# A change to a kernel

A Trainium2 kernel in Tile for eight cores. Each change is traced through the code before it is run; then its result is given, and at the end why.

## The inputs

From the reference program:

~~~python
D_MODEL = 1024
BATCH = 1
SEQ = 1024
DEPTH = 1
HEAD_DIM = 64
N_HEADS_A = 8
N_KV_A = 2
GQA_GROUP = N_HEADS_A // N_KV_A
N_HEADS_B = 8
WIDTH_A = N_HEADS_A * HEAD_DIM
WIDTH_B = N_HEADS_B * HEAD_DIM
KV_WIDTH_A = N_KV_A * HEAD_DIM
IN_WIDTH = WIDTH_A + 2 * KV_WIDTH_A + 3 * WIDTH_B
D_FF = 2816
CONV_WIDTH = 3
GRID_W = 64
ROPE_THETA = 10000.0
ROPE_AXIS_DIM = HEAD_DIM // 2
Q_BLOCK = 128
DIL_BLOCK = 64
DILATED_PATTERNS = ((128, 1), (512, 4), (2048, 16))
NORM_EPS = 1e-6
NEG_INF = -1e30
kernel_name = "hybrid_gqa_axialrope_dilated_alibi_convffn"
_drawn_inputs = setup_float32
def setup_float32(seed: int = 0) -> dict:
    key = jax.random.key(0)
    ks = jax.random.split(key, 16)
    f32 = jnp.float32
    def gain(k, n):
        return 1.0 + 0.05 * jax.random.normal(k, (n,), f32)
    return {
        "x": jax.random.normal(ks[0], (BATCH, SEQ, D_MODEL), f32),
        "norm1_g": gain(ks[1], D_MODEL),
        "w_in": jax.random.normal(ks[2], (D_MODEL, IN_WIDTH), f32) * D_MODEL ** -0.5,
        "qa_norm_g": gain(ks[3], HEAD_DIM),
        "ka_norm_g": gain(ks[4], HEAD_DIM),
        "qb_norm_g": gain(ks[5], HEAD_DIM),
        "kb_norm_g": gain(ks[6], HEAD_DIM),
        "outa_norm_g": gain(ks[7], WIDTH_A),
        "outb_norm_g": gain(ks[8], WIDTH_B),
        "w_out": jax.random.normal(ks[9], (WIDTH_A + WIDTH_B, D_MODEL), f32) * (WIDTH_A + WIDTH_B) ** -0.5,
        "norm2_g": gain(ks[10], D_MODEL),
        "w_up": jax.random.normal(ks[11], (D_MODEL, 2 * D_FF), f32) * D_MODEL ** -0.5,
        "conv_w": jax.random.normal(ks[12], (CONV_WIDTH, 2 * D_FF), f32) * CONV_WIDTH ** -0.5,
        "conv_b": 0.02 * jax.random.normal(ks[13], (2 * D_FF,), f32),
        "w_down": jax.random.normal(ks[14], (D_FF, D_MODEL), f32) * D_FF ** -0.5,
    }
def setup_float32(seed=0):
    import zlib
    import numpy as np
    out = dict(_drawn_inputs(seed))
    spreads = {}
    factors = {'conv_b': 4.717}
    for name, (base, spread) in spreads.items():
        noise = np.random.default_rng([zlib.crc32(name.encode()), seed]).standard_normal(out[name].shape)
        drawn = base * np.exp(spread * noise) if base else spread * noise
        out[name] = __import__('jax').numpy.asarray(drawn.astype(out[name].dtype))
    for name, factor in factors.items():
        out[name] = (out[name] * factor).astype(out[name].dtype)
    return out
def setup_inputs():
    return {k: jnp.asarray(v).astype(jnp.bfloat16) for k, v in setup_float32(0).items()}
~~~

## The kernel

This version passes the check below. Parts that the changes do not touch are left out, as marked.

~~~python
import contextlib
import numpy as np
import concourse.bass as bass
from concourse import mybir
BF = mybir.dt.bfloat16
F32 = mybir.dt.float32
I32 = mybir.dt.int32
A = mybir.AluOpType
AF = mybir.ActivationFunctionType
AX = mybir.AxisListType
ET = mybir.EngineType
EPS = 1e-6
NEG = -1e30
LIMIT = 0x41A00000
GRP = [list(range(8))]
def input_shard_spec():
    return {}
def _bf16(a):
    return np.ascontiguousarray(a.astype(mybir.dt.np(BF)))
def _tables():
    rows = 1024 // 64
    row = np.repeat(np.arange(rows, dtype=np.float32), 64)
    col = np.tile(np.arange(64, dtype=np.float32), rows)
# ... lines 24 to 26 left out
    C = np.concatenate([cr, cr, cc, cc], 1)
    S = np.concatenate([-sr, sr, -sc, sc], 1)
# ... lines 29 to 42 left out
def kernel(tc, ins, outs):
    nc = tc.nc
    V, S, G, T = nc.vector, nc.scalar, nc.gpsimd, nc.tensor
# ... lines 46 to 50 left out
    es = contextlib.ExitStack()
    def sbp(st, name, side="left", bufs=1):
        return st.enter_context(tc.sbuf_pool(name=name, bufs=bufs, side=side, reuse_waits="tile"))
    def psp(st, name, side="left", bufs=1):
        return st.enter_context(tc.psum_pool(name=name, bufs=bufs, side=side, reuse_waits="tile"))
    with es:
        cst = sbp(es, "cst")
        wts = sbp(es, "wts")
        ident = cst.tile([128, 128], BF, name="ident")
        vecT = cst.tile([128, 4, 44], F32, name="vecT")
        taps = cst.tile([128, 11, 4, 3, 33], BF, name="taps")
        gT = cst.tile([128, 3, 8], F32, name="gT")
        blk = cst.tile([128, 128], BF, name="blk")
        onesD = cst.tile([128, 128], BF, name="onesD")
        epsc = cst.tile([128, 1], F32, name="epsc")
        send = [cst.tile([128, 8, 66 + 2 * h], BF, name=f"send{h}") for h in range(2)]
        recv = [cst.tile([128, 8, 66 + 2 * h], BF, name=f"recv{h}") for h in range(2)]
        xown = [cst.tile([128, 8, 66 + 2 * h], BF, name=f"xown{h}") for h in range(2)]
        wout = wts.tile([128, 8, 1024], BF, name="wout")
        wup = [wts.tile([128, 8, 2, 256], BF, name=f"wup{i}") for i in range(11)]
        ea = contextlib.ExitStack()
        att = sbp(ea, "att", "right")
        pap = sbp(ea, "pap", "right", 3)
        eb = contextlib.ExitStack()
        p1 = sbp(eb, "p1")
        wk = sbp(eb, "wk", bufs=2)
        vec = att.tile([44, 4, 128], BF, name="vec")
        vg = att.tile([8, 3, 128], BF, name="vg")
        gq = p1.tile([128, 4, 64], BF, name="gq")
        gr = p1.tile([1, 4, 64], BF, name="gr")
        x_sb = p1.tile([128, 8, 1024], BF, name="x_sb")
        w_sb = p1.tile([128, 8, 6, 64], BF, name="w_sb")
        tab = p1.tile([128, 2, 8, 64], BF, name="tab")
        xT = p1.tile([128, 8, 1028], BF, name="xT")
        ropeC = p1.tile([128, 8, 2, 64], BF, name="ropeC")
        ropeS = p1.tile([128, 8, 2, 64], BF, name="ropeS")
        gsw = p1.tile([128, 2, 64], BF, name="gsw")
        ebt = att.tile([128, 640], BF, name="ebt")
        bias = att.tile([128, 640], BF, name="bias")
        def loadx(t0, n=1):
            nc.sync.dma_start(
                out=x_sb[:, t0 : t0 + n, :],
                in_=ins["x"][0, 128 * t0 : 128 * (t0 + n), :].rearrange("(t p) d -> p t d", p=128),
            )
        loadx(0)
        S.dma_start(out=ident[:], in_=d_id[:])
        S.dma_start(out=vg[0:8, 0, :], in_=ins["norm1_g"].rearrange("(j p) -> j p", p=128))
        for n, g in enumerate(["qa_norm_g", "qb_norm_g", "ka_norm_g", "kb_norm_g"]):
            S.dma_start(out=gr[:, n, :], in_=ins[g][:].rearrange("(o d) -> o d", o=1))
        S.preload_act_table_set("natural_log_exp_and_others")
        pid = nc.sync.partition_id()
        pidv = nc.vector.partition_id()
        wi = ins["w_in"]
        wqb = wi[:, 768:2304].rearrange("(k p) (i c) -> p k i c", p=128, i=3)
        wkv = wi[:, 512:768].rearrange("(k p) (i c) -> p k i c", p=128, i=2)
        wqa = wi[:, 0:512].rearrange("(k p) c -> p k c", p=128)
        for kk in range(2):
            ks = slice(4 * kk, 4 * kk + 4)
            nc.sync.dma_start(out=w_sb[:, ks, 0, :], in_=wqa[:, ks, bass.ds(pid * 64, 64)])
            for i in range(3):
                nc.sync.dma_start(out=w_sb[:, ks, 1 + 2 * i, :], in_=wqb[:, ks, i, bass.ds(pid * 64, 64)])
            for i in range(2):
                nc.sync.dma_start(out=w_sb[:, ks, 2 + 2 * i, :], in_=wkv[:, ks, i, bass.ds((pid // 4) * 64, 64)])
            if kk == 0:
                loadx(1)
        nc.sync.dma_start(out=tab[:], in_=d_cs[:])
        for t in range(2, 8):
            loadx(t)
        nc.sync.dma_start(out=ebt[:], in_=d_exp[bass.ds(pid, 1), :, :].rearrange("o p f -> (o p) f"))
        nc.sync.dma_start(out=bias[:], in_=d_bias[bass.ds(pid, 1), :, :].rearrange("o p f -> (o p) f"))
        wo = ins["w_out"].rearrange("(two r p) n -> two p r n", two=2, p=64)
        for r in range(8):
            for two in range(2):
                nc.sync.dma_start(out=wout[64 * two : 64 * two + 64, r, :], in_=wo[two, :, r, :])
        wu = ins["w_up"].rearrange("(k p) (g n) -> g p k n", p=128, g=2)
        for i in range(11):
            for g in range(2):
# ... lines 128 to 137 left out
        with ea:
            cc = ec.enter_context(tc.collective(replica_groups=GRP, shared_outs=[recv[0][:], recv[1][:]], sems=2))
            qTA = att.tile([128, 1024], BF, name="qTA")
            kTA = att.tile([128, 1024], BF, name="kTA")
            qTB = att.tile([128, 1024], BF, name="qTB")
            kTB = att.tile([128, 1024], BF, name="kTB")
            vv = att.tile([128, 8, 4, 64], BF, name="vv")
            vB4 = att.tile([128, 8, 128], BF, name="vB4")
            msx = p1.tile([128, 8], F32, name="msx")
            cab = att.tile([128, 2], F32, name="cab")
            cmx = att.tile([128, 1], F32, name="cmx")
            gab = p1.tile([128, 4, 64], F32, name="gab")
            gmx = p1.tile([128, 4], F32, name="gmx")
            gB = p1.tile([128, 64], BF, name="gB")
            gBT = att.tile([128, 1], F32, name="gBT")
# ... lines 153 to 155 left out
            for t in (qTA, qTB):
                V.memset(t[64:128, :], 0.0)
            G.dma_start(out=vg[0:8, 1, :], in_=ins["norm2_g"].rearrange("(j p) -> j p", p=128))
            G.dma_start(out=vg[0:8, 2, 0:64], in_=ins["outa_norm_g"].rearrange("(j p) -> j p", p=64))
            G.dma_start(out=vg[0:8, 2, 64:128], in_=ins["outb_norm_g"].rearrange("(j p) -> j p", p=64))
            G.dma_start(out=vec[0:44, 0:3, :], in_=ins["conv_w"].rearrange("w (j p) -> j w p", p=128))
            G.dma_start(out=vec[0:44, 3, :], in_=ins["conv_b"].rearrange("(j p) -> j p", p=128))
            for h in range(2):
                G.memset(send[h][:], 0.0)
            G.memset(vv[:, :, 1:3, :], 1.0)
            G.memset(vB4[:, :, 0:64], 1.0)
            G.memset(xT[:, :, 0:2], 0.0)
            G.memset(xT[:, :, 1026:1028], 0.0)
            man = lambda *e: tc.manual_schedule(engines=set(e))
            two = psp(es, "two", bufs=2)
            big = psp(ea, "big", "right", 2)
            po = psp(ea, "po", "right", 1)
            def bank():
                return two.tile([128, 512], F32, name="pt", tag="pt")
            def bankb():
                return two.tile([128, 8, 128], BF, name="ptb", tag="pt")
            def pair():
                return big.tile([128, 2, 512], F32, name="ps", tag="ps")
            def small(src, rows, n):
                ps = bankb()
                for s in range(n):
                    T.transpose(ps[:, s, 0:rows], src[0:rows, s, :], ident[0:rows, 0:rows])
                return ps[:, 0:n, 0:rows]
            def warm(n):
                ps = bank()
                for _ in range(n):
                    T.matmul(ps[:], ident[:], x_sb[:, 0, 0:512], start=True, stop=True)
            kr = kTB[:].rearrange("d (m r) -> d r m", r=4)
            qr = qTB[:].rearrange("d (m r) -> d r m", r=4)
            WIN = [
# ... lines 191 to 193 left out
            mx = att.tile([128, 24], F32, name="mx")
            mxb = att.tile([128, 24], BF, name="mxb")
            rc = att.tile([128, 2, 512], F32, name="rc")
            rcb = [rc[:, i, :].bitcast(BF).rearrange("p (a b) -> p a b", a=2) for i in range(2)]
            rb = rc[0:1].rearrange("p a b -> p (a b)")
            def span(h, t):
                lo, hi = max(128 * t - 64, 512 * h, 0), min(128 * t + 192, 512 * h + 512)
                return lo, hi, lo - 128 * t + 64
            class Attention:
                def __init__(self, h, slow, o=None):
                    self.h, self.slow, self.o, self.P = h, slow, o, {}
                    self.nB = 0
                    self.steps = [("a", 0), ("a", 1), ("a", 2), ("b1", 0), ("b2", 0), ("a", 3)]
                    if h:
                        self.steps = [("b1", 0), ("b2", 0), ("a", 0), ("a", 1), ("a", 2), ("a", 3)]
                def scores(self, n):
                    kind, i = self.steps[n]
                    h, slow, q0 = self.h, self.slow, 512 * self.h
                    ps = pair()
                    if slow:
                        P = rcb[n % 2]
                    else:
                        P = pap.tile([128, 2, 512], BF, name="P", tag="P")
                    self.P[n] = P
                    f = lambda ap: ap.rearrange("p a b -> p (a b)")
                    if kind == "a":
                        for u in range(2):
                            t = 2 * i + u
                            T.matmul(ps[:, u, :], kTA[:, 128 * t : 128 * t + 128], qTA[:, q0 : q0 + 512], start=True, stop=True)
                        S.activation(P[:], ps[:], AF.Exp)
                    elif kind == "b1":
                        for t, bk, off in WIN[h]:
                            lo, hi, e0 = span(h, t)
                            o = ps[:, bk, off : off + hi - lo]
                            T.matmul(o, kTB[:, 128 * t : 128 * t + 128], qTB[:, lo:hi], start=True, stop=not slow)
                            if slow:
                                T.matmul(o, ident[:], bias[:, e0 : e0 + hi - lo], start=False, stop=True)
                        S.activation(f(P[:])[:, 0:960], f(ps[:])[:, 0:960], AF.Exp)
                        if not slow:
                            V.tensor_tensor(
                                P[:, 0].rearrange("p (a b) -> p a b", a=2),
                                P[:, 0].rearrange("p (a b) -> p a b", a=2),
                                ebt[:, 0:256].unsqueeze(1).to_broadcast([128, 2, 256]),
                                A.mult,
                            )
                            for t, bk, off in WIN[h][2:]:
                                lo, hi, e0 = span(h, t)
                                o = P[:, bk, off : off + hi - lo]
                                V.tensor_tensor(o, o, ebt[:, e0 : e0 + hi - lo], A.mult)
                    else:
                        e0 = 256 + 128 * (1 - h)
                        for r in range(4):
                            for a in range(2):
                                o = ps[:, r // 2, 256 * (r % 2) + 128 * a : 256 * (r % 2) + 128 * a + 128]
                                T.matmul(
                                    o, kr[:, r, 128 * a : 128 * a + 128], qr[:, r, 128 * h : 128 * h + 128], start=True, stop=not slow
                                )
                                if slow:
                                    T.matmul(o, ident[:], bias[:, e0 + 128 * a : e0 + 128 * a + 128], start=False, stop=True)
                        S.activation(P[:], ps[:], AF.Exp)
                        if not slow:
                            g = lambda ap: ap.rearrange("p b (r c) -> p (b r) c", r=2)
                            V.tensor_tensor(g(P[:]), g(P[:]), ebt[:, e0 : e0 + 256].unsqueeze(1).to_broadcast([128, 4, 256]), A.mult)
                def to_b(self, out, lhsT, rhs):
                    self.nB += 1
                    T.matmul(out, lhsT, rhs, start=(self.nB == 1), stop=(self.nB == 13), skip_group_check=True)
                def values(self, n):
                    if self.o is None:
                        self.o = [po.tile([128, 512], F32, name=f"o{i}", tag=f"o{i}") for i in range(2)]
                    oA, oB = self.o
                    kind, i = self.steps[n]
                    h, q0, P = self.h, 512 * self.h, self.P.pop(n)
                    f = lambda ap: ap.rearrange("p a d -> p (a d)")
                    if kind == "a":
                        for u in range(2):
                            t = 2 * i + u
                            T.matmul(oA[:], f(vv[:, t, 0:2, :]), P[:, u, :], start=(t == 0), stop=(t == 7))
                    elif kind == "b1":
                        for t, bk, off in WIN[h]:
                            lo, hi, _e = span(h, t)
                            self.to_b(oB[:, lo - q0 : hi - q0], f(vv[:, t, 2:4, :]), P[:, bk, off : off + hi - lo])
                    else:
                        ov = oB[:].rearrange("p (m r) -> p r m", r=4)
                        for r in range(4):
                            for a in range(2):
                                c = 256 * (r % 2) + 128 * a
                                self.to_b(ov[:, r, :], vB4[:, 2 * r + a, :], P[:, r // 2, c : c + 128])
                def all(self):
                    for n in range(6):
                        self.scores(n)
                        if n > 1:
                            self.values(n - 2)
                    self.values(4)
                    self.values(5)
            psP, qns, psTs, chain = {}, {}, {}, {}
            def turn(t):
                psT = psTs[t] = bankb()
                for k in range(8):
                    T.transpose(psT[:, k, :], x_sb[:, t, 128 * k : 128 * k + 128], ident[:])
                V.tensor_copy(xT[:, :, 2 + 128 * t : 130 + 128 * t], psT[:])
            def sqx(t):
                scr = wk.tile([128, 1024], BF, name="scr")
                S.activation(scr[:], x_sb[:, t, :], AF.Square, accum_out=msx[:, t : t + 1])
            def project(t, k0=0, k1=8):
                if t % 2 == 0 and k0 == 0:
                    psP[t // 2] = pair()
                for k in range(k0, k1):
                    T.matmul(
                        psP[t // 2][:, t % 2, 0:384],
                        xT[:, k, 2 + 128 * t : 130 + 128 * t],
                        w_sb[:, k].rearrange("p i c -> p (i c)"),
                        start=(k == 0),
                        stop=(k == 7),
                    )
            def norms1(tp):
                t0 = 2 * tp
                ps = psP[tp]
                mm = wk.tile([128, 2, 5], F32, name="mm")
                e2 = wk.tile([128, 2], F32, name="e2")
                m4 = wk.tile([128, 2, 4], F32, name="m4")
                sq = wk.tile([128, 2, 256], BF, name="sq")
                r5 = wk.tile([128, 2, 5], F32, name="r5")
                S.activation(sq[:], ps[:, :, 0:256], AF.Square)
                V.tensor_scalar(mm[:, :, 4], msx[:, t0 : t0 + 2], 1.0 / 1024, EPS, A.mult, A.add)
                V.tensor_scalar(e2[:], msx[:, t0 : t0 + 2], EPS / 1024, EPS * EPS, A.mult, A.add)
                V.tensor_reduce(m4[:], sq[:].rearrange("p t (h d) -> p t h d", d=64), AX.X, A.add)
                V.scalar_tensor_tensor(
                    mm[:, :, 0:4], m4[:], 1.0 / 64, e2[:].unsqueeze(2).to_broadcast([128, 2, 4]), A.mult, A.add
                )
                chain[tp] = (mm, r5)
            def norms2(tp):
                t0 = 2 * tp
                ps = psP[tp]
                mm, r5 = chain[tp]
                S.activation(mm[:], mm[:], AF.Ln)
                S.activation(r5[:], mm[:], AF.Exp, scale=-0.5)
                qn = qns[tp] = wk.tile([128, 2, 2, 2, 64], BF, name="qn")
                V.tensor_tensor(
                    qn[:].rearrange("p u n a d -> p u (n a) d"),
                    ps[:, :, 0:256].rearrange("p u (h d) -> p u h d", d=64),
                    r5[:, :, 0:4].unsqueeze(3).to_broadcast([128, 2, 4, 64]),
                    A.mult,
                )
                t1 = wk.tile([128, 4, 64], BF, name="t1")
                qa = qn[:, :, :, 0, :].rearrange("p u n d -> p (u n) d")
                (V if tp == 3 else G).tensor_tensor(t1[:], qa, ropeC[:, t0 : t0 + 2].rearrange("p u n d -> p (u n) d"), A.mult)
                V.tensor_tensor(
                    vv[:, t0 : t0 + 2, 0:4:3, :],
                    ps[:, :, 256:384].rearrange("p u (h d) -> p u h d", d=64),
                    r5[:, :, 4:5].unsqueeze(3).to_broadcast([128, 2, 2, 64]),
                    A.mult,
                )
                chain[tp] = t1
            def norms3(tp):
                t0 = 2 * tp
                t1, qn = chain[tp], qns[tp]
                qa = qn[:, :, :, 0, :].rearrange("p u n d -> p (u n) d")
                t2 = wk.tile([128, 4, 64], BF, name="t2")
                hv = lambda ap: ap.rearrange("p u (b h i) -> p u b h i", b=2, h=2)
                for h in range(2):
                    V.tensor_tensor(
                        hv(t2[:])[:, :, :, h, :],
                        hv(qa)[:, :, :, 1 - h, :],
                        hv(ropeS[:, t0 : t0 + 2].rearrange("p u n d -> p (u n) d"))[:, :, :, h, :],
                        A.mult,
                    )
                V.tensor_tensor(qa, t1[:], t2[:], A.add)
            def rotate(tp):
                qn = qns[tp]
                psq = bankb().rearrange("p (n u) c -> p n u c", n=4)
                for u in range(2):
                    for n in range(2):
                        T.transpose(psq[:, n, u, :], qn[:, u, n].rearrange("p a d -> p (a d)"), ident[:])
                cs = slice(256 * tp, 256 * tp + 256)
                V.tensor_copy(qTA[0:64, cs], psq[0:64, 0].rearrange("p t c -> p (t c)"))
                V.tensor_copy(kTA[0:64, cs], psq[0:64, 1].rearrange("p t c -> p (t c)"))
                S.copy(qTB[0:64, cs], psq[64:128, 0].rearrange("p t c -> p (t c)"))
                S.mul(kTB[0:64, cs], psq[64:128, 1].rearrange("p t c -> p (t c)"), gBT[64:128, 0:1])
            def scale_w(E, k):
                w = w_sb[:, k].rearrange("p i c -> p (i c)")
                if E is S:
                    S.mul(w, w, gT[:, 0, k : k + 1])
                else:
                    E.tensor_scalar(w, w, gT[:, 0, k : k + 1], None, A.mult)
            with man(ET.PE, ET.Activation, ET.DVE):
                pg = bank()
                T.matmul(pg[:, 0:256], onesD[0:1, :], gr[:].rearrange("o n d -> o (n d)"), start=True, stop=True)
                V.tensor_copy(gT[:, 0:1, :], small(vg[:, 0:1, :], 8, 1))
                pgv = pg[:, 0:256].rearrange("p (n d) -> p n d", d=64)
                V.tensor_scalar(gq[:, 0:2, :], pgv[:, 0:2, :], 128.0, None, A.mult)
                V.tensor_scalar(gq[:, 2:4, :], pgv[:, 2:4, :], 1024.0, None, A.mult)
                sqx(0)
                turn(0)
                warm(6)
                V.tensor_tensor(gB[:], gq[:, 1, :], gq[:, 3, :], A.mult)
                V.scalar_tensor_tensor(gab[:], gq[:], -1.0, gq[:], A.mult, A.max)
                V.tensor_reduce(gmx[:], gab[:], AX.X, A.max)
                V.scalar_tensor_tensor(cab[:], gmx[:, 0:2], 64 * 1.02, gmx[:, 2:4], A.mult, A.mult)
                V.tensor_reduce(cmx[:], cab[:], AX.X, A.max)
                V.tensor_scalar(cab[:], cab[:], -1.0, None, A.mult)
                for k in range(4):
                    scale_w(V, k)
                turn(1)
                project(0, 0, 4)
                ps = bankb()
                T.transpose(ps[0:64, 0, :], gB[:], ident[:])
                V.tensor_copy(gBT[64:128, :], ps[0:64, 0, 0:1])
                gv = gq[:].rearrange("p (n two) d -> p n two d", two=2)[:, :, 0, :]
                sw = lambda ap: ap.rearrange("p n (b h i) -> p (n b) h i", b=2, h=2)
                for h in range(2):
                    V.tensor_copy(
                        sw(gsw[:])[:, :, h, :],
                        gq[:].rearrange("p (n two) (b h i) -> p n two b h i", two=2, b=2, h=2)[:, :, 0, :, 1 - h, :],
                    )
                sqx(1)
                warm(3)
                for k in range(4, 8):
                    scale_w(V if k % 2 else S, k)
                project(0, 4, 8)
                turn(2)
                project(1)
                turn(3)
                for n in range(2):
                    G.tensor_tensor(ropeC[:, :, n, :], tab[:, 0], gv[:, n : n + 1, :].to_broadcast([128, 8, 64]), A.mult)
                norms1(0)
                for n in range(2):
                    V.tensor_tensor(ropeS[:, :, n, :], tab[:, 1], gsw[:, n : n + 1, :].to_broadcast([128, 8, 64]), A.mult)
                sqx(2)
                norms2(0)
                sqx(3)
                for p in range(1, 4):
                    project(2 * p)
                    if p < 3:
                        turn(2 * p + 2)
                    else:
                        for kT, qT, i in ((kTA, qTA, 0), (kTB, qTB, 1)):
                            V.tensor_scalar(qT[64:65, :], kT[64:65, :], cab[64:65, i : i + 1], None, A.mult)
                        att0 = Attention(0, False)
                        att0.scores(0)
                    norms3(p - 1)
                    project(2 * p + 1)
                    if p < 3:
                        turn(2 * p + 3)
                    norms1(p)
                    rotate(p - 1)
                    if p < 3:
                        sqx(2 * p + 2)
                    norms2(p)
                    if p < 3:
                        sqx(2 * p + 3)
                att0.scores(1)
                norms3(3)
                att0.scores(2)
                att0.values(0)
                rotate(3)
                att0.scores(3)
                att0.values(1)
                for h in range(2):
                    V.tensor_copy(xown[h][:], xT[:, :, bass.ds(pidv * 64 + 512 * h, 66 + 2 * h)])
                creg = nc.values_load(
                    cmx[0:1, 0:1].bitcast(I32),
                    engines=[ET.PE, ET.Activation, ET.DVE],
                    skip_runtime_bounds_check_because="only compared with a constant",
                )
            eb.close()
            dr = ea.enter_context(tc.tile_pool(name="dr", bufs=1, space=bass.MemoryType.DRAM))
            dvb = dr.tile([1024, 64], BF, name="dvb")
            for a in range(2):
                G.dma_start(
                    out=dvb[512 * a : 512 * a + 512, :].rearrange("(t p) d -> p t d", p=128),
                    in_=vv[:, 4 * a : 4 * a + 4, 3, :],
                )
                G.dma_start(
                    out=vB4[:].rearrange("p (r a) d -> p a r d", a=2)[:, a, :, 64:128],
                    in_=dvb[512 * a : 512 * a + 512, :].rearrange("(p r) d -> p r d", r=4),
                )
            ffl = sbp(es, "ffl")
            wdn = ffl.tile([128, 22, 1024], BF, name="wdn")
            wd = ins["w_down"].rearrange("(j p) n -> p j n", p=128)
            for j in range(22):
                for c in range(2):
                    nc.sync.dma_start(out=wdn[:, j, 512 * c : 512 * c + 512], in_=wd[:, j, 512 * c : 512 * c + 512])
            NT = [64, 66]
            NW = [66, 68]
            x1 = [ffl.tile([128, 8, 66 + 2 * h], BF, name=f"x1{h}") for h in range(2)]
            hT = [ffl.tile([128, 8, 66 + 2 * h], BF, name=f"hT{h}") for h in range(2)]
            sq1 = ffl.tile([128, 8, 68], BF, name="sq1")
            xg = ffl.tile([128, 8, 68], BF, name="xg")
            mixn = ffl.tile([128, 8, 68], BF, name="mixn")
            rr = [ffl.tile([128, 68], BF, name=f"rr{i}") for i in range(2)]
            rf = ffl.tile([128, 68], F32, name="rf")
            def rstd(h, ps, out):
                W = NW[h]
                S.activation(rf[:, 0:W], ps[:, 0:W], AF.Ln, bias=epsc[:])
                S.activation(out[:, 0:W], rf[:, 0:W], AF.Exp, scale=-0.5)
            def gain(k):
                return lambda n: gT[:, k, :].unsqueeze(2).to_broadcast([128, 8, n])
            def tail1(h):
                W = NW[h]
                rv = recv[h][:, :, 0:W]
                E = G if h else V
                V.tensor_tensor(sq1[:, :, 0:W], rv, rv, A.mult)
                E.tensor_tensor(xg[:, :, 0:W], rv, gain(2)(W), A.mult)
                ps = bank()
                for k in range(8):
                    T.matmul(ps[:, 0:W], blk[:], sq1[:, k, 0:W], start=(k == 0), stop=(k == 7))
                rstd(h, ps, rr[0])
                V.tensor_tensor(mixn[:, :, 0:W], xg[:, :, 0:W], rr[0][:, 0:W].unsqueeze(1).to_broadcast([128, 8, W]), A.mult)
            def tail2(h, m0):
                W = NW[h]
                px = bank()
                pv = px[:, 0 : 4 * W].rearrange("p (m w) -> p m w", m=4)
                for i in range(4):
                    m = m0 + i
                    for k in range(8):
                        T.matmul(pv[:, i, :], wout[:, k, 128 * m : 128 * m + 128], mixn[:, k, 0:W], start=(k == 0), stop=(k == 7))
                V.tensor_tensor(x1[h][:, m0 : m0 + 4, 0:W], pv, xown[h][:, m0 : m0 + 4, 0:W], A.add)
                xv = x1[h][:, m0 : m0 + 4, 0:W]
                V.tensor_tensor(sq1[:, m0 : m0 + 4, 0:W], xv, xv, A.mult)
                (G if h else V).tensor_tensor(
                    xg[:, m0 : m0 + 4, 0:W], xv, gT[:, 1, m0 : m0 + 4].unsqueeze(2).to_broadcast([128, 4, W]), A.mult
                )
            def tail3(h):
                W = NW[h]
                ps = bank()
                for k in range(8):
                    T.matmul(ps[:, 0:W], onesD[:], sq1[:, k, 0:W], start=(k == 0), stop=(k == 7))
                rstd(h, ps, rr[1])
                V.tensor_tensor(hT[h][:, :, 0:W], xg[:, :, 0:W], rr[1][:, 0:W].unsqueeze(1).to_broadcast([128, 8, W]), A.mult)
            def maxima():
                for t in range(8):
# ... lines 525 to 534 left out
                    T.matmul(pb[:, 0, 0:n], qTB[0:64, 128 * t : 128 * t + 128], kTB[0:64, lo:hi], start=True, stop=False)
                    T.matmul(pb[:, 0, 0:n], ident[:], bias[:, e0 : e0 + n], start=False, stop=True)
                    r, a = t // 2, t % 2
                    T.matmul(pb[:, 1, 0:256], qr[0:64, r, 128 * a : 128 * a + 128], kr[0:64, r, :], start=True, stop=False)
                    for b in range(2):
                        i = 1 - (b - a)
                        T.matmul(
                            pb[:, 1, 128 * b : 128 * b + 128],
                            ident[:],
                            bias[:, 256 + 128 * i : 384 + 128 * i],
                            start=False,
                            stop=True,
                        )
                    V.reduce_max(mx[:, 8 + t : 9 + t], pb[:, 0, 0:n], AX.X)
# ... lines 549 to 551 left out
                for i in range(3):
                    pr = pair()
                    row = pr[0:1].rearrange("p a b -> p (a b)")
                    for t in range(8):
                        T.matmul(row[:, 128 * t : 128 * t + 128], mxb[:, 8 * i + t : 8 * i + t + 1], ident[:], start=True, stop=True)
                    if i == 0:
                        S.mul(qTA[64:65, :], row, -1.0)
                    elif i == 1:
                        S.copy(rb, row)
                    else:
                        rv = rb.rearrange("o (m r) -> o r m", r=4)
                        V.tensor_tensor(rv, rv, row.rearrange("o (r m) -> o r m", r=4), A.max)
                        S.mul(qTB[64:65, :], rb, -1.0)
            def divide(h, o, which):
                ol, oo = ((64, 0), (0, 64))[which]
                dst = rc[oo : oo + 64, which, :]
                S.activation(dst, o[which][ol : ol + 64, :], AF.Ln)
                S.activation(dst, dst, AF.Exp, scale=-1.0)
                V.tensor_tensor(
                    send[h][oo : oo + 64, :, 2:66],
                    o[which][oo : oo + 64, :].rearrange("p (t c) -> p t c", c=64),
                    dst.rearrange("p (t c) -> p t c", c=64),
                    A.mult,
                )
            def halo(h):
                s = send[h]
                V.tensor_copy(s[:, 1:8, 0:2], s[:, 0:7, 64:66])
                if h:
                    V.tensor_copy(s[:, 0, 0:2], send[0][:, 7, 64:66])
                    V.tensor_copy(s[:, 0:7, 66:68], s[:, 1:8, 2:4])
            def exchange(h):
                inc = cc.remote_dma_broadcast_einops(
                    recv[h][:], send[h][:], remote_sem=cc.sems[h], rearrange="R p S f -> S p R f"
                )
                cc.wait_inc(cc.sems[h], inc, acquire=[recv[h][:]])
            at = Attention(1, False)
            with man(ET.PE, ET.Activation, ET.DVE):
                att0.scores(4)
                att0.values(2)
                att0.scores(5)
                att0.values(3)
                at.scores(0)
                att0.values(4)
                att0.values(5)
                with tc.If(creg > LIMIT, preferred_fallthrough_block=False):
                    maxima()
                    Attention(0, True, att0.o).all()
                divide(0, att0.o, 1)
                divide(0, att0.o, 0)
                at.scores(1)
                halo(0)
                exchange(0)
                V.tensor_copy(gT[:, 1:3, :], small(vg[:, 1:3, :], 8, 2))
                V.tensor_copy(vecT[:], small(vec[:], 44, 4))
                at.scores(2)
                at.values(0)
                at.scores(3)
                at.values(1)
                at.scores(4)
                at.values(2)
                tail1(0)
                at.scores(5)
                at.values(3)
                tail2(0, 0)
                tail2(0, 4)
                at.values(4)
                tail3(0)
                at.values(5)
                with tc.If(creg > LIMIT, preferred_fallthrough_block=False):
                    Attention(1, True, at.o).all()
                divide(1, at.o, 1)
                divide(1, at.o, 0)
                halo(1)
                exchange(1)
            for w in range(3):
                for g in range(2):
                    for j in range(2):
                        G.tensor_copy(
                            taps[:, :, 2 * g + j, w, :],
                            vecT[:, w, 22 * g + j : 22 * g + 22 : 2].unsqueeze(2).to_broadcast([128, 11, 33]),
                        )
        ec.close()
        ffr = sbp(es, "ffr", "right")
        fw = sbp(es, "fw", "right", 2)
        fc = sbp(es, "fc", "right", 9)
        fg = sbp(es, "fg", "right", 4)
        act = [ffr.tile([128, 22, 64 + 2 * h], BF, name=f"act{h}") for h in range(2)]
        yT = ffr.tile([128, 8, 66], BF, name="yT")
        osb = [ffr.tile([66, 1024], BF, name=f"osb{h}") for h in range(2)]
        pu = psp(es, "pu", "right", 3)
        pd = psp(es, "pd", "right", 1)
        held = {}
        half = []
# ... lines 645 to 659 left out
        def up(h, i):
            W, n = NW[h], NT[h]
            ps = pu.tile([128, 512], F32, name="pu", tag="pu")
# ... lines 663 to 673 left out
            u = fw.tile([128, 4, W], BF, name="u", tag="u")
            S.copy(u[:], pv)
            m = fw.tile([128, 4, 3, n], BF, name="m", tag="m")
# ... lines 677 to 686 left out
            c = fc.tile([128, 4, n], BF, name="c", tag="c")
# ... lines 688 to 690 left out
        def glu(h, i):
            n = NT[h]
            c = held.pop((h, i))
            ge = fg.tile([128, 2, n], BF, name="ge", tag="ge")
            for j in range(2):
                b = 2 * i + j
                S.activation(ge[:, j], c[:, j], AF.Gelu_apprx_tanh, bias=vecT[:, 3, b : b + 1])
            G.tensor_tensor(act[h][:, 2 * i : 2 * i + 2, :], c[:, 2:4], ge[:], A.mult)
        d0 = pd.tile([128, 8, 64], F32, name="d0")
        d1 = pd.tile([128, 2, 512], F32, name="d1")
        dv = [[d0[:, m, :] for m in range(8)], [d1[:, m // 4, 66 * (m % 4) : 66 * (m % 4) + 66] for m in range(8)]]
        def down(h, j, m0=0, m1=8):
            for m in range(m0, m1):
                first = j == 0 and (m == 0 or (h == 1 and m == 4))
                T.matmul(
                    dv[h][m], wdn[:, j, 128 * m : 128 * m + 128], act[h][:, j, :], start=first, stop=(j == 21), skip_group_check=True
                )
        def rows(h, m0, m1):
            n = NT[h]
            src = d0[:, m0:m1, :] if h == 0 else d1[:, m0 // 4, 0:264].rearrange("p (m w) -> p m w", m=4)[:, m0 % 4 : (m1 - 1) % 4 + 1]
            V.tensor_tensor(yT[:, m0:m1, 0:n], src, x1[h][:, m0:m1, 1 : 1 + n], A.add)
        def cols(h, m0, m1):
            n = NT[h]
            ps = bankb()
            w = 128 * (m1 - m0)
            for m in range(m0, m1):
                T.transpose(ps[0:n, m - m0, :], yT[:, m, 0:n], ident[:])
            S.copy(osb[h][0:n, 128 * m0 : 128 * m1], ps[0:n].rearrange("p m c -> p (m c)")[:, 0:w])
        M = (ET.PE, ET.Activation, ET.DVE, ET.Pool)
        out = outs[0][0]
        pend = []
        def step(h, i, glus):
            up(h, i)
            for _ in range(glus):
                if pend:
                    glu(*pend.pop(0))
            pend.append((h, i))
# ... lines 728 to 743 left out
            def gather(dst, src, i):
                inc = c2.remote_dma_broadcast_einops(dst, src, remote_sem=c2.sems[i], repeat="R p f -> S p R f")
                c2.wait_inc(c2.sems[i], inc, acquire=[dst])
# ... lines 747 to 773 left out
~~~

## The check

Each version is built for the chip and then run in the instruction-level simulator with its race detector on. The run must end, and the outputs must be finite and agree with the reference within bounds. A version can fail by a data race, a semaphore race, a deadlock, NaN or inf, wrong values, a read of memory that it has not written, or a refusal by the build. The simulator fills memory that was never written with NaN and refuses most reads of bytes that still belong to an earlier tile. Tile gives a tile its slot at its first write; tiles of one tag take their slots in the order in which the code first writes them, while other ready work may be reordered; a deadlock over slots is found when the kernel is built.

## Change 1, to the kernel above

~~~diff
--- before.py
+++ after.py
@@ -70,7 +70,7 @@
         wup = [wts.tile([128, 8, 2, 256], BF, name=f"wup{i}") for i in range(11)]
         ea = contextlib.ExitStack()
         att = sbp(ea, "att", "right")
-        pap = sbp(ea, "pap", "right", 3)
+        pap = sbp(ea, "pap", "right", 4)
         eb = contextlib.ExitStack()
         p1 = sbp(eb, "p1")
         wk = sbp(eb, "wk", bufs=2)
@@ -93,10 +93,11 @@
                 in_=ins["x"][0, 128 * t0 : 128 * (t0 + n), :].rearrange("(t p) d -> p t d", p=128),
             )
         loadx(0)
+        loadx(1)
         S.dma_start(out=ident[:], in_=d_id[:])
         S.dma_start(out=vg[0:8, 0, :], in_=ins["norm1_g"].rearrange("(j p) -> j p", p=128))
         for n, g in enumerate(["qa_norm_g", "qb_norm_g", "ka_norm_g", "kb_norm_g"]):
-            S.dma_start(out=gr[:, n, :], in_=ins[g][:].rearrange("(o d) -> o d", o=1))
+            G.dma_start(out=gr[:, n, :], in_=ins[g][:].rearrange("(o d) -> o d", o=1))
         S.preload_act_table_set("natural_log_exp_and_others")
         pid = nc.sync.partition_id()
         pidv = nc.vector.partition_id()
@@ -111,8 +112,6 @@
                 nc.sync.dma_start(out=w_sb[:, ks, 1 + 2 * i, :], in_=wqb[:, ks, i, bass.ds(pid * 64, 64)])
             for i in range(2):
                 nc.sync.dma_start(out=w_sb[:, ks, 2 + 2 * i, :], in_=wkv[:, ks, i, bass.ds((pid // 4) * 64, 64)])
-            if kk == 0:
-                loadx(1)
         nc.sync.dma_start(out=tab[:], in_=d_cs[:])
         for t in range(2, 8):
             loadx(t)
@@ -290,7 +289,8 @@
                 psT = psTs[t] = bankb()
                 for k in range(8):
                     T.transpose(psT[:, k, :], x_sb[:, t, 128 * k : 128 * k + 128], ident[:])
-                V.tensor_copy(xT[:, :, 2 + 128 * t : 130 + 128 * t], psT[:])
+            def evac(t):
+                V.tensor_copy(xT[:, :, 2 + 128 * t : 130 + 128 * t], psTs.pop(t)[:])
             def sqx(t):
                 scr = wk.tile([128, 1024], BF, name="scr")
                 S.activation(scr[:], x_sb[:, t, :], AF.Square, accum_out=msx[:, t : t + 1])
@@ -322,32 +322,31 @@
                 )
                 chain[tp] = (mm, r5)
             def norms2(tp):
-                t0 = 2 * tp
-                ps = psP[tp]
                 mm, r5 = chain[tp]
                 S.activation(mm[:], mm[:], AF.Ln)
                 S.activation(r5[:], mm[:], AF.Exp, scale=-0.5)
+            def norms3(tp):
+                t0 = 2 * tp
                 qn = qns[tp] = wk.tile([128, 2, 2, 2, 64], BF, name="qn")
                 V.tensor_tensor(
                     qn[:].rearrange("p u n a d -> p u (n a) d"),
-                    ps[:, :, 0:256].rearrange("p u (h d) -> p u h d", d=64),
-                    r5[:, :, 0:4].unsqueeze(3).to_broadcast([128, 2, 4, 64]),
+                    psP[tp][:, :, 0:256].rearrange("p u (h d) -> p u h d", d=64),
+                    chain[tp][1][:, :, 0:4].unsqueeze(3).to_broadcast([128, 2, 4, 64]),
                     A.mult,
                 )
                 t1 = wk.tile([128, 4, 64], BF, name="t1")
                 qa = qn[:, :, :, 0, :].rearrange("p u n d -> p (u n) d")
                 (V if tp == 3 else G).tensor_tensor(t1[:], qa, ropeC[:, t0 : t0 + 2].rearrange("p u n d -> p (u n) d"), A.mult)
+                chain[tp] += (t1, qa)
+            def norms4(tp):
+                t0 = 2 * tp
+                mm, r5, t1, qa = chain[tp]
                 V.tensor_tensor(
                     vv[:, t0 : t0 + 2, 0:4:3, :],
-                    ps[:, :, 256:384].rearrange("p u (h d) -> p u h d", d=64),
+                    psP[tp][:, :, 256:384].rearrange("p u (h d) -> p u h d", d=64),
                     r5[:, :, 4:5].unsqueeze(3).to_broadcast([128, 2, 2, 64]),
                     A.mult,
                 )
-                chain[tp] = t1
-            def norms3(tp):
-                t0 = 2 * tp
-                t1, qn = chain[tp], qns[tp]
-                qa = qn[:, :, :, 0, :].rearrange("p u n d -> p (u n) d")
                 t2 = wk.tile([128, 4, 64], BF, name="t2")
                 hv = lambda ap: ap.rearrange("p u (b h i) -> p u b h i", b=2, h=2)
                 for h in range(2):
@@ -358,17 +357,29 @@
                         A.mult,
                     )
                 V.tensor_tensor(qa, t1[:], t2[:], A.add)
-            def rotate(tp):
+            def turnq(tp):
                 qn = qns[tp]
-                psq = bankb().rearrange("p (n u) c -> p n u c", n=4)
+                psq = psTs["q", tp] = bankb().rearrange("p (n u) c -> p n u c", n=4)
                 for u in range(2):
                     for n in range(2):
                         T.transpose(psq[:, n, u, :], qn[:, u, n].rearrange("p a d -> p (a d)"), ident[:])
+            def evacq(tp):
+                psq = psTs.pop(("q", tp))
                 cs = slice(256 * tp, 256 * tp + 256)
                 V.tensor_copy(qTA[0:64, cs], psq[0:64, 0].rearrange("p t c -> p (t c)"))
                 V.tensor_copy(kTA[0:64, cs], psq[0:64, 1].rearrange("p t c -> p (t c)"))
                 S.copy(qTB[0:64, cs], psq[64:128, 0].rearrange("p t c -> p (t c)"))
                 S.mul(kTB[0:64, cs], psq[64:128, 1].rearrange("p t c -> p (t c)"), gBT[64:128, 0:1])
+            def classes(a):
+                pv = psTs["v", a] = bank()[:, 0:256].rearrange("p (r d) -> p r d", r=4)
+                for i in range(4):
+                    for r in range(4):
+                        T.matmul(
+                            pv[32 * i : 32 * i + 32, r, :], ident[:, r:128:4], vv[:, 4 * a + i, 3, :], start=True, stop=True,
+                            tile_position=(0, 32 * i),
+                        )
+            def evacv(a):
+                V.tensor_copy(vB4[:].rearrange("p (r a) d -> p a r d", a=2)[:, a, :, 64:128], psTs.pop(("v", a)))
             def scale_w(E, k):
                 w = w_sb[:, k].rearrange("p i c -> p (i c)")
                 if E is S:
@@ -376,78 +387,91 @@
                 else:
                     E.tensor_scalar(w, w, gT[:, 0, k : k + 1], None, A.mult)
             with man(ET.PE, ET.Activation, ET.DVE):
+                V.tensor_copy(gT[:, 0:1, :], small(vg[:, 0:1, :], 8, 1))
+                sqx(0)
+                turn(0)
+                evac(0)
                 pg = bank()
                 T.matmul(pg[:, 0:256], onesD[0:1, :], gr[:].rearrange("o n d -> o (n d)"), start=True, stop=True)
-                V.tensor_copy(gT[:, 0:1, :], small(vg[:, 0:1, :], 8, 1))
                 pgv = pg[:, 0:256].rearrange("p (n d) -> p n d", d=64)
                 V.tensor_scalar(gq[:, 0:2, :], pgv[:, 0:2, :], 128.0, None, A.mult)
                 V.tensor_scalar(gq[:, 2:4, :], pgv[:, 2:4, :], 1024.0, None, A.mult)
-                sqx(0)
-                turn(0)
-                warm(6)
+                turn(1)
+                warm(5)
+                evac(1)
+                sqx(1)
                 V.tensor_tensor(gB[:], gq[:, 1, :], gq[:, 3, :], A.mult)
+                for k in range(4):
+                    scale_w(V, k)
+                project(0, 0, 4)
                 V.scalar_tensor_tensor(gab[:], gq[:], -1.0, gq[:], A.mult, A.max)
                 V.tensor_reduce(gmx[:], gab[:], AX.X, A.max)
                 V.scalar_tensor_tensor(cab[:], gmx[:, 0:2], 64 * 1.02, gmx[:, 2:4], A.mult, A.mult)
                 V.tensor_reduce(cmx[:], cab[:], AX.X, A.max)
                 V.tensor_scalar(cab[:], cab[:], -1.0, None, A.mult)
-                for k in range(4):
-                    scale_w(V, k)
-                turn(1)
-                project(0, 0, 4)
                 ps = bankb()
                 T.transpose(ps[0:64, 0, :], gB[:], ident[:])
                 V.tensor_copy(gBT[64:128, :], ps[0:64, 0, 0:1])
                 gv = gq[:].rearrange("p (n two) d -> p n two d", two=2)[:, :, 0, :]
                 sw = lambda ap: ap.rearrange("p n (b h i) -> p (n b) h i", b=2, h=2)
+                for k in range(4, 8):
+                    scale_w(V if k % 2 else S, k)
+                project(0, 4, 8)
                 for h in range(2):
                     V.tensor_copy(
                         sw(gsw[:])[:, :, h, :],
                         gq[:].rearrange("p (n two) (b h i) -> p n two b h i", two=2, b=2, h=2)[:, :, 0, :, 1 - h, :],
                     )
-                sqx(1)
-                warm(3)
-                for k in range(4, 8):
-                    scale_w(V if k % 2 else S, k)
-                project(0, 4, 8)
-                turn(2)
-                project(1)
-                turn(3)
                 for n in range(2):
                     G.tensor_tensor(ropeC[:, :, n, :], tab[:, 0], gv[:, n : n + 1, :].to_broadcast([128, 8, 64]), A.mult)
-                norms1(0)
+                turn(2)
+                evac(2)
+                project(1)
                 for n in range(2):
                     V.tensor_tensor(ropeS[:, :, n, :], tab[:, 1], gsw[:, n : n + 1, :].to_broadcast([128, 8, 64]), A.mult)
-                sqx(2)
-                norms2(0)
-                sqx(3)
+                att0 = Attention(0, False)
                 for p in range(1, 4):
+                    turn(2 * p + 1)
+                    evac(2 * p + 1)
+                    norms1(p - 1)
+                    sqx(2 * p)
                     project(2 * p)
+                    if p > 1:
+                        turnq(p - 2)
+                        evacq(p - 2)
                     if p < 3:
                         turn(2 * p + 2)
-                    else:
+                    norms2(p - 1)
+                    norms3(p - 1)
+                    if p < 3:
+                        evac(2 * p + 2)
+                    norms4(p - 1)
+                    if p == 1:
                         for kT, qT, i in ((kTA, qTA, 0), (kTB, qTB, 1)):
                             V.tensor_scalar(qT[64:65, :], kT[64:65, :], cab[64:65, i : i + 1], None, A.mult)
-                        att0 = Attention(0, False)
-                        att0.scores(0)
-                    norms3(p - 1)
                     project(2 * p + 1)
-                    if p < 3:
-                        turn(2 * p + 3)
-                    norms1(p)
-                    rotate(p - 1)
-                    if p < 3:
-                        sqx(2 * p + 2)
-                    norms2(p)
-                    if p < 3:
-                        sqx(2 * p + 3)
+                    sqx(2 * p + 1)
+                norms1(3)
+                att0.scores(0)
                 att0.scores(1)
+                turnq(2)
+                evacq(2)
+                norms2(3)
                 norms3(3)
+                classes(0)
+                norms4(3)
+                evacv(0)
                 att0.scores(2)
+                att0.scores(3)
                 att0.values(0)
-                rotate(3)
-                att0.scores(3)
+                turnq(3)
+                evacq(3)
+                classes(1)
+                evacv(1)
                 att0.values(1)
+                att0.scores(4)
+                att0.values(2)
+                att0.scores(5)
                 for h in range(2):
                     V.tensor_copy(xown[h][:], xT[:, :, bass.ds(pidv * 64 + 512 * h, 66 + 2 * h)])
                 creg = nc.values_load(
@@ -456,17 +480,6 @@
                     skip_runtime_bounds_check_because="only compared with a constant",
                 )
             eb.close()
-            dr = ea.enter_context(tc.tile_pool(name="dr", bufs=1, space=bass.MemoryType.DRAM))
-            dvb = dr.tile([1024, 64], BF, name="dvb")
-            for a in range(2):
-                G.dma_start(
-                    out=dvb[512 * a : 512 * a + 512, :].rearrange("(t p) d -> p t d", p=128),
-                    in_=vv[:, 4 * a : 4 * a + 4, 3, :],
-                )
-                G.dma_start(
-                    out=vB4[:].rearrange("p (r a) d -> p a r d", a=2)[:, a, :, 64:128],
-                    in_=dvb[512 * a : 512 * a + 512, :].rearrange("(p r) d -> p r d", r=4),
-                )
             ffl = sbp(es, "ffl")
             wdn = ffl.tile([128, 22, 1024], BF, name="wdn")
             wd = ins["w_down"].rearrange("(j p) n -> p j n", p=128)
@@ -586,11 +599,8 @@
                 cc.wait_inc(cc.sems[h], inc, acquire=[recv[h][:]])
             at = Attention(1, False)
             with man(ET.PE, ET.Activation, ET.DVE):
-                att0.scores(4)
-                att0.values(2)
-                att0.scores(5)
+                at.scores(0)
                 att0.values(3)
-                at.scores(0)
                 att0.values(4)
                 att0.values(5)
                 with tc.If(creg > LIMIT, preferred_fallthrough_block=False):
~~~

### Trace

1. The hunks in order.
   - `pap` goes from 3 to 4 slots of 2 KiB.
   - `loadx(1)` moves ahead of the weights, and the four `gr` loads move from `S` to `G`.
   - `turn` is split into `turn` and `evac` (tag `pt`, two banks).
   - `norms2`/`norms3` become `norms2`/`norms3`/`norms4` (tags of `wk`, `psP` in tag `ps`).
   - `rotate` becomes `turnq`/`evacq`. New `classes`/`evacv` fill `vB4[..., 64:128]` through a `pt` bank.
   - The manual sequence is reordered, with `att0.scores(4)`, `values(2)` and `scores(5)` moved ahead of `eb.close()`.
   - The DRAM bounce through `dvb` is removed, and `at.scores(0)` moves ahead of `att0.values(3)`.

2. Space: does one more 2 KiB slot fit? Bytes per partition, each tile rounded up to 32.
   - `cst`: 256+704+8736+96+256+256+32+6432 = 16768.
   - `wts`: 16384+90112 = 106496.
   - `att`: `vec` 1024, `vg` 768, `ebt` and `bias` 2560, the q/k tiles 8192, `vv` 4096, `vB4` 2048, three small ones 96, `mx` and `mxb` 160, `rc` 4096 = 23040.
   - `pap`: 8192.
   - `p1`: 1024+16384+6144+2048+16448+4096+256+32+1024+32+128 = 47616.
   - `wk`: 2×(2048+64+32+32+1024+64+1024+512+512) = 10624.
   - The sum is 212736. The Trainium skill's SBUF page gives 224 − 16 KiB, about 208 KiB usable, which is 212992. The printed tiles leave at most 256 bytes of that. Lines 46-50, 128-137 and 153-155 are left out, so this is tight but not shown to overflow. `ffl` opens after `eb` closes and is smaller than `p1` plus `wk`.

3. Loads. `gr` is still written before `T.matmul(pg[:, 0:256], onesD[0:1, :], gr...)`; the issuer changes, and Tile derives the wait from the tile access. A plain same-dtype copy is legal from GpSimd.

4. `pt` banks, two slots. First trip: `small` is drained into `gT`; `turn(0)` is drained by `evac(0)`; `pg` is drained by the two `gq` lines. `turn(1)` and `warm(5)` then hold two slots until `evac(1)`. Middle trip p=2: `turn(5)`/`evac(5)`, `turnq(0)`/`evacq(0)`, `turn(6)`, with `evac(6)` after `norms3(1)`. At most two tiles live. Last part: `turnq(2)`, `classes(0)`, `turnq(3)`, `classes(1)`, each drained before two more follow. No cycle arises here.

5. Producers of `xT` and `msx`. `project(2)` uses `evac(2)` from before the loop; `project(3)` uses `evac(3)` of p=1; `project(4)` uses `evac(4)` of p=1; `project(7)` uses `evac(7)` of p=3. `norms1(1)` at p=2 needs `sqx(2)` and `sqx(3)`, both in p=1. `norms1(3)` follows `sqx(6)` and `sqx(7)`. All columns are written first.

6. `wk` tags. `qn` of tp=2 is taken in p=3 after `turnq(0)` in p=2; `qn` of tp=3 follows `turnq(1)` in p=3. `chain[tp]` is a pair when `norms2` unpacks it, and grows to four by `+=` in `norms3` before `norms4` unpacks four. Nothing is left dangling.

7. `ps` pairs, two slots. `psP[2]` at p=2 follows `norms4(0)`; `psP[3]` at p=3 follows `norms4(1)`. `att0.scores(0)` takes the slot of `psP[2]`, finished by `norms4(2)`. Question: must `att0.scores(1)` have the slot of `psP[3]`, still to be read by `norms3(3)` and `norms4(3)`? If slots rotated strictly, PE would wait for `norms4(3)`, which needs `norms2(3)`, which sits on ScalarE behind the Exp of `scores(1)`: a cycle. But a tile receives a slot at its first write, from a free pool. The pair of `scores(0)` is released by `S.activation(P[:], ps[:], AF.Exp)`, which depends on nothing later, so `scores(1)` takes that slot. `scores(2)` comes after `norms4(3)`. The cycle does not close under free-pool allocation.

8. `P` slots. Scores 0 to 3 fill four. `values(0)` and `values(1)` free two; `scores(4)`, `values(2)`, `scores(5)` leave 3, 4 and 5 live; `at.scores(0)` makes four. `values(3)` to `values(5)` then drain. `at.scores(1)` and later ones fit.

9. Attention inputs. `scores(0)` and `scores(1)` need columns 0 to 511 of the A tiles: `evacq(0)` at p=2 and `evacq(1)` at p=3. Row 64 of `qT` is written at p=1, after `cab` is negated; `evacq` touches only rows 0:64. `scores(2)` reads key tiles 4 and 5, columns 512 to 767, from `evacq(2)`. `scores(3)` is `b1`: by `span`, tiles 0 to 4 give 192+256+256+192+64 = 960 columns, matching the 960 of the Exp, and tile 4 ends at 639. `scores(4)` reads all keys and follows `evacq(3)`.

10. `classes` arithmetic. Output partition 32i+m, class r, selects token 128(4a+i)+r+4m = 512a+4(32i+m)+r. The removed load put `512a + 4p + r` at `vB4[p, 2r+a]`. With p=32i+m these agree for i=0, m=0 (token 512a+r) and i=3, m=31 (512a+508+r). `vv` index 3 is the B half, and `(r a)` gives slot 2r+a.

11. `classes` legality. The stationary `ident[:, r:128:4]` is 128×32, the moving operand 128×64, and the output 32 partitions by 64 fp32 at partition 32i, matching `tile_position=(0, 32 * i)`. The PSUM page states that `start` clears bits, not data, in the bank and written quadrant; nothing accumulates across r, so earlier classes survive. It also allows different column tiles in one bank, and every matmul spans all 128 rows. All 128×256 elements are written before `evacv`, which runs on VectorE behind Tile's dependency. `classes(0)` needs `vv` tiles 0 to 3 from `norms4(0)` and `norms4(1)`; `classes(1)` needs tiles 4 to 7 and follows `norms4(3)`.

12. The removed block carried the writes of `vB4[..., 64:128]` and the waits on `dvb`; `evacv` now supplies them before `att0.values(4)`. `xown` reads `xT` after `evac(7)` and before `eb.close()`. `att0.o` is first written at `values(0)`, and `at.o` only after `divide(0, ...)`.

13. Weighing. No data or semaphore fault was found, and the values are the same selection done by PE. The riskiest access is the `scores(1)` pair beside a live `psP[3]`, closed by the Exp of `scores(0)` releasing its slot. The narrow SBUF margin is second. The forecast is that the version passes.

Verdict before the run: it passes the check (chance of passing: 77 in 100).

### Result

The version passed the check.

## Why change 1 passed

A near version deadlocked:

~~~text
concourse.bass_interp.DeadlockException: Deadlock detected!
Tile ps_602 (needed by I-604, InstMatmult from kernel.py::221) is waiting for a slot of tag 'ps' (without tag= or offset=, a tile's tag is its name) of pool 'big' (bufs=2); all of that tag's slots are held by ps_513, ps_584.
If the tiles on a line above must be live at the same time, raise bufs= for their tag or give some of them another tag.
Core 0, ins I-605, InstMatmult from kernel.py::221 deadlocked waiting for instruction I-604, InstMatmult from kernel.py::221 to start in instruction I-605
[cut]
~~~

From that version to this one:

~~~diff
--- before.py
+++ after.py
@@ -442,6 +442,4 @@
                     if p < 3:
                         turn(2 * p + 2)
-                    else:
-                        att0.scores(0)
                     norms2(p - 1)
                     norms3(p - 1)
@@ -455,4 +453,5 @@
                     sqx(2 * p + 1)
                 norms1(3)
+                att0.scores(0)
                 att0.scores(1)
                 turnq(2)
~~~

The tightest place is tag `ps` of pool `big`, two slots, in the last loop trip. `project(6)` gives `psP[3]` the second slot while `psP[2]` still holds the first until `norms4(2)` has read it.

Here `att0.scores(0)` stands after the loop and `norms1(3)`. By then `norms2(2)`, `norms3(2)` and `norms4(2)` precede it on the manually scheduled engines, so `psP[2]` can be released. `att0.scores(1)` then needs only the pair of `scores(0)`, which `S.activation(P[:], ps[:], AF.Exp)` finishes reading; `psP[3]` may stay live until `norms4(3)`.

The near version called `att0.scores(0)` after `project(6)`, `turnq(1)` and `evacq(1)`, and before `norms2(p - 1)`. Its message says `ps_602` waits for tag `ps` while `ps_513` and `ps_584` hold both slots. The eight matmuls of `project(6)`, the tile and four transposes of `turnq(1)` and the four copies of `evacq(1)` fill the 17 numbers between `ps_584` and `ps_602`, so `ps_602` is the pair of `scores(0)`, and the two holders, the pairs created before it, are `psP[2]` and `psP[3]`. Releasing `psP[2]` needs the `Ln`/`Exp` of `norms2(2)`, which in written order stand behind the Exp of `scores(0)` on the same ScalarE queue, and that Exp needs the blocked matmul. So the cycle closes.

Slot at first write is Tile's stated behaviour, and the message confirms the slot wait. Written order inside `man(...)` is read from `tc.manual_schedule`; the failure bears it out, because a `norms2(2)` free to run ahead would have let `psP[2]` go. A deadlock at build leaves nothing for a chip.

The trace in hindsight. Step 7 decided it: it placed `scores(0)` after `norms4(2)` and let its Exp free the pair for `scores(1)`. Step 4 is false in "`turn(1)` and `warm(5)` then hold two slots until `evac(1)`": the bank of `warm` has no reader and is free after its fifth matmul; only the bank of `turn(1)` waits for `evac(1)`. The sums of step 2 recount to 212736, leaving at most 256 bytes; the pass settles that the left-out lines do not overflow the space. It also settles the free-pool question of step 7. Step 2 rested on the left-out lines; step 9 did too for row 64 of `kTA` and `kTB`, whose writer is not printed.

To carry over. When a score step is moved among pipelined projections under a manual schedule, count the live tiles of its PSUM tag at its first write. Then check that no reader which must free a slot, and nothing that reader waits for, stands behind that step's own activation on the same engine.
